# A change to a kernel

A Trainium2 kernel in raw Bass. Each change is traced through the code before it is run; then its result is given, and at the end why.

## The inputs

From the reference program:

~~~python
D_MODEL = 2048
BATCH = 1
SEQ = 256
DEPTH = 1
HEAD_DIM = 128
N_ATTN_HEADS = 8
ATTN_WIDTH = N_ATTN_HEADS * HEAD_DIM
N_CONV_GROUPS = 8
CONV_CH = N_CONV_GROUPS * HEAD_DIM
MIX_WIDTH = ATTN_WIDTH + CONV_CH
IN_COLS = 3 * ATTN_WIDTH + 2 * CONV_CH
CONV_K = 31
MOBA_BLOCK = 256
MOBA_TOPK = 3
Q_CHUNK = 128
D_FF = -(-8 * D_MODEL // (3 * 256)) * 256
N_MOD = 6
RMS_EPS = 1e-6
LN_EPS = 1e-5
NEG_INF = -1e30
CTX_LEN = 256
GRID_W = 64
N_MIXERS = 3
MIXER_NA = 0
MIXER_GMLP = 1
MIXER_CONV = 2
NA_HEADS = 16
HEAD_DIM_2 = D_MODEL // NA_HEADS
WIN_H = 8
WIN_W = 16
QROWS = 2
GM_WIDTH = 2 * D_MODEL
GM_GROUPS = 16
GM_GROUP_DIM = GM_WIDTH // GM_GROUPS
GM_CHUNK = 128
FFN_DIM = 5504
EPS = 1e-6
_drawn_inputs = setup_inputs
def setup_inputs(seed=0):
    out = dict(first_inputs(seed))
    for name, value in second_inputs(seed + 1).items():
        if name != "x":
            out[name + "_2"] = value
    return out
def setup_inputs(seed=0):
    import zlib
    import numpy as np
    out = dict(_drawn_inputs(seed))
    spreads = {}
    factors = {'mix_pre_g': 8.0,
     'mix_post_g': 8.0,
     'conv_b': 5.942,
     'conv_ln_g': 8.0,
     'conv_ln_b': 8.0,
     'ffn_pre_g': 7.252,
     'ffn_post_g': 8.0,
     'norm_mix_g_2': 8.0,
     'b_ada_2': 3.362,
     'na_q_g_2': 8.0,
     'na_k_g_2': 8.0,
     'na_rpb_2': 8.0,
     'ffn_conv_b_2': 42.974,
     'norm_ffn_g_2': 8.0}
    for name, (base, spread) in spreads.items():
        noise = np.random.default_rng([zlib.crc32(name.encode()), seed]).standard_normal(out[name].shape)
        drawn = base * np.exp(spread * noise) if base else spread * noise
        out[name] = __import__('jax').numpy.asarray(drawn.astype(out[name].dtype))
    for name, factor in factors.items():
        out[name] = (out[name] * factor).astype(out[name].dtype)
    return out
~~~

## The kernel

This version passes the check below. Parts that the changes do not touch are left out, as marked.

~~~python
from contextlib import ExitStack
import concourse.bass as bass
from concourse import mybir
F32 = mybir.dt.float32
F32R = mybir.dt.float32r
ALU = mybir.AluOpType
ACT = mybir.ActivationFunctionType
AX = mybir.AxisListType.X
P = 128
D = 2048
KD = D // P
SEQ = 256
NT = SEQ // P
HD = 128
C = 512
GH = C // HD
TILE = 1024
RING = 4
CT = KD * C // TILE
H1 = 8
TAPS = 31
# ... lines 22 to 26 left out
GRID = 64
ROWS = SEQ // GRID
RPB_H, RPB_W = 15, 31
DR = 2 * ROWS - 1
LANES = 2 * GRID
NEG = -1e30
SCALE = float(HD) ** -0.5
RMS_EPS = 1e-6
LN_EPS = 1e-5
T_AG = 0
T_QKV1 = T_AG + 4 * CT
# ... lines 38 to 45 left out
UNITS = 2 * KD
def program(nc, ins, out):
    ctx = ExitStack()
    with ctx:
        names = [0]
        base = -(-nc.sbuf_base // 64) * 64
        def at(name, shape, offset, dt=F32):
            return nc.alloc_sbuf_tensor_at(name, shape, dt, offset=base + offset)
        KB = 1024
        x = at("x", [P, NT, D], 0)
        tmp = at("tmp", [P, D], 16 * KB)
# ... lines 57 to 62 left out
        junk = at("junk", [P, D], 40 * KB)
        raw = at("raw", [P, RING, TILE], 56 * KB)
        w_hi = at("w_hi", [P, RING, TILE], 72 * KB, F32R)
        w_lo = at("w_lo", [P, RING, TILE], 88 * KB, F32R)
        ada = at("ada", [P, 2, TILE], 104 * KB)
        start = [at(f"start{n}", [P, 2, TILE], a * KB) for n, a in enumerate((16, 104, 136, 144))]
        acc0 = at("acc0", [P, D], 112 * KB)
        acc1 = at("acc1", [P, D], 120 * KB)
        ff = at("ff", [P, 48, SEQ], 128 * KB)
        hc_hi = at("hc_hi", [P, KD, SEQ], 144 * KB, F32R)
        hc_lo = at("hc_lo", [P, KD, SEQ], 160 * KB, F32R)
        PADT = TAPS - 1 + SEQ
        u_pad = at("u_pad", [P, H1, PADT], 144 * KB)
        causal = at("causal", [P, NT, SEQ], 154 * KB)
        cvec = at("cvec", [P, 24 + H1 * TAPS], 156 * KB)
        mean1 = at("mean1", [P, P], 158 * KB)
        rstd_ln = at("rstd_ln", [P, SEQ], 159 * KB)
        st_vec = at("st_vec", [112, P], 128 * KB)
# ... lines 81 to 87 stand in the diff
        v_n = at("v_n", [P, 2 * NT, C], E + 12 * KB)
        p_t = at("p_t", [P, 2, C], E + 20 * KB)
        bias_t = at("bias_t", [P, 2, SEQ], E + 24 * KB)
# ... lines 91 to 97 stand in the diff
        gate_t = at("gate_t", [P, GH, SEQ], E + 12 * KB)
        f_hi = at("f_hi", [P, 2, SEQ], E + 16 * KB, F32R)
        f_lo = at("f_lo", [P, 2, SEQ], E + 18 * KB, F32R)
# ... lines 101 to 109 left out
        qg = at("qg", [P, HD], S0 + 3040)
        kg = at("kg", [P, HD], S0 + 3552)
# ... lines 112 to 115 left out
        assert base + S0 + 5024 <= nc.sbuf_usable_end
        ps = ctx.enter_context(nc.psum_tensor("ps", [P, 8, C], F32))
        table_d = nc.dram_tensor("rpb_table", (H2 * DR, GRID, LANES), F32, kind="Internal").ap()
        skew_d = nc.dram_tensor("rpb_skewed", (GRID, H2 * DR, GRID), F32, kind="Internal").ap()
        TABLE_PARTS = 8
        TABLE_ROWS = H2 * DR // TABLE_PARTS
        TABLE_DMAS = H2 + 2 * TABLE_PARTS + 1
        def sem(name):
            return ctx.enter_context(nc.semaphore(name))
        raw_landed = [sem(f"raw_landed{i}") for i in range(RING)]
        hi_ready = sem("hi_ready")
        lo_ready = sem("lo_ready")
# ... lines 128 to 135 left out
        small_landed = sem("small_landed")
# ... lines 137 to 149 left out
        xn_ready = sem("xn_ready")
        hhi_ready = sem("hhi_ready")
        hlo_ready = sem("hlo_ready")
# ... lines 153 to 159 stand in the diff
        dev_ready = sem("dev_ready")
        sq_ready = sem("sq_ready")
        sq_read = sem("sq_read")
# ... lines 163 to 188 left out
        USE2 = {"a1": 0, "q1": 1, "qkv2": 3}
        F_OUT1, F_DOWN1 = 0, KD
        F_OUT2 = F_DOWN1 + FF1 // P
# ... lines 192 to 199 stand in the diff
            return (ff[:, H1 + c, :], u_pad[:, c, tap:tap + SEQ],
                    cvec[:, 3 * H1 + c * TAPS + tap:3 * H1 + c * TAPS + tap + 1])
        def prob_of(u, nkt):
            return prob_1[:, u % 4, :] if nkt == NT else prob[:, u % 2, :]
        HALVES = 2
        HK = KD // HALVES
        BLOCKS = KD // 2
        HOPS = 2 * KD
        HTILES = 3 * HK // 2
        START_TILES = HALVES * HTILES
        EARLY_UNITS = 2 * UNITS - 7 * CT
        block = ctx.enter_context(nc.Block())
        @block.sync
        def _(sp):
            def tile_cols(T, j, w, j2, col, width=C):
                s = j % RING
                dst = raw[:, s, 0:2 * width].rearrange("p (k n) -> p k n", k=2)
                src = w.rearrange("(k p) n -> p k n", p=P)[:, 2 * j2:2 * j2 + 2, bass.ds(col, width)]
                sp.wait_ge(lo_ready, T + j + 1)
                sp.dma_start(dst, src).then_inc(raw_landed[s], 16)
            def tile_rows(T, j, w, row):
                s = j % RING
                src = w[bass.ds(row, P), j % 2 * TILE:(j % 2 + 1) * TILE]
                sp.wait_ge(lo_ready, T + j + 1)
                sp.dma_start(raw[:, s, :], src).then_inc(raw_landed[s], 16)
            def unit(w, sec, n, row, half):
                src = w[bass.ds(row, P), sec * D + half * TILE:sec * D + (half + 1) * TILE]
                sp.wait_ge(ada_used, n + 1)
                sp.dma_start(ada[:, half, :], src).then_inc(ada_landed[half], 16)
            def bias_row(n, which, b, sec):
                acc = (acc0, acc1, tmp)[which]
                sp.wait_ge(acc_clear, n)
                sp.dma_start(acc[0:1, :], b[0:1, sec * D:(sec + 1) * D]).then_inc(acc_bias[which], 16)
            w_in, w_out1, w_gate, w_up1, w_down1 = (ins[k][0] for k in ("w_in", "w_out", "w_gate", "w_up", "w_down"))
            w_qkv, w_o2, w_up2, w_down2 = (ins[k][0] for k in ("na_w_qkv_2", "na_w_o_2", "ffn_w_up_2", "ffn_w_down_2"))
            ada1, ada2 = ins["ada_w"][0], ins["w_ada_2"][0]
            b1, b2 = ins["ada_b"], ins["b_ada_2"]
            bias_row(1, 1, b1, 0)
            bias_row(2, 0, b1, 1)
            def ag_col(i, g):
                return (3 + g) * H1 * HD + C * i
            sp.wait_ge(vec_landed, 16 * 7)
            def start_tile(n):
                tile_cols(T_AG, n, w_in, n // 3, ag_col(*((0, 0), (0, 1), (1, 0))[n % 3]))
            for s in range(HALVES):
                for p_ in range(BLOCKS * s, BLOCKS * (s + 1)):
                    q = p_ % BLOCKS
                    if q == BLOCKS - 1:
                        for n in range(RING):
                            start_tile(HTILES * s + n)
                    for sec in range(2):
# ... lines 251 to 253 left out
                        src = ada1[2 * q * P:2 * (q + 1) * P, sec * D + s * TILE:sec * D + (s + 1) * TILE]
                        sp.dma_start(start[slot][:, :, :], src.rearrange("(k p) n -> p k n", p=P))\
                            .then_inc(start_landed[slot], 16)
                    if s and 1 <= q <= RING:
                        start_tile(HTILES * s - RING + q - 1)
                for n in range(RING, 2 * RING):
                    start_tile(HTILES * s + n)
            def qkv1(i, j):
                tile_cols(T_QKV1 + 3 * CT * i, j, w_in, j % CT, j // CT * H1 * HD + C * i)
            def mixer_unit(n):
                unit(ada1, 2 + n // UNITS, UNITS * 2 + n, n % UNITS // 2 * P, n % 2)
            bias_row(3, 0, b1, 2)
            bias_row(4, 1, b1, 3)
            sp.wait_ge(start_step, HALVES * HOPS)
            for n in range(EARLY_UNITS):
                mixer_unit(n)
                if n % 2:
                    start_tile(START_TILES - RING + n // 2)
            for j in range(3):
                tile_cols(T_AG, START_TILES + j, w_in, j, ag_col(1, 1))
            for n in range(CT):
                if n + 3 < CT:
                    tile_cols(T_AG, START_TILES + n + 3, w_in, n + 3, ag_col(1, 1))
                else:
                    qkv1(0, n + 3 - CT)
                mixer_unit(EARLY_UNITS + n)
            for i in range(2):
                for n in range(3 * CT):
# ... lines 282 to 288 left out
                    mixer_unit(EARLY_UNITS + CT + 3 * CT * i + n)
            def rows_pairs(T0, w, pairs, per_pair=0, sec=0, n0=0, ada_w=None, start=0):
                with sp.Fori(start, pairs) as i:
# ... lines 292 to 321 left out
            def ff1_loop(start, end, w, sec, n0):
                with sp.Fori(start, end) as i:
# ... lines 324 to 345 left out
            def qkv2(i, j):
                tile_cols(T_QKV2 + i * (3 * CT), j, w_qkv, j % CT, i * C + j // CT * D)
# ... lines 348 to 363 left out
            with sp.Fori(1, 3) as i:
# ... lines 365 to 402 left out
        def _(pool):
# ... lines 404 to 412 left out
            pool.affine_select(out=ident[:, :], in_=ident[:, :], compare_op=ALU.not_equal, fill=1.0, base=0,
                               pattern=[[-1, P]], channel_multiplier=1).then_inc(const_ready, 1)
            pool.memset(mean1[:, :], 1.0 / (H1 * HD)).then_inc(const_ready, 1)
# ... lines 416 to 438 stand in the diff
            lo_dr, lane = RPB_H // 2 - (ROWS - 1), GRID - 1 - RPB_W // 2
            for h in range(H2):
                pool.dma_start(tab[h * DR:(h + 1) * DR, lane:lane + RPB_W],
# ... lines 442 to 448 left out
            for n in range(TABLE_PARTS):
                src = bass.AP(table_d.tensor, n * TABLE_ROWS * GRID * LANES + GRID - 1,
                              [[LANES - 1, GRID], [GRID * LANES, TABLE_ROWS], [1, GRID]])
                pool.dma_start(skew_s[:, n * TABLE_ROWS:(n + 1) * TABLE_ROWS, :], src).then_inc(table_landed, 16)
# ... lines 453 to 463 left out
            def unit_bias(i, u):
                c = u % 2
                pool.wait_ge(max_ready, i * PER_GROUP + (UNITS1 + u - 1))
                for r in range(2):
                    src = skew_d[:, bass.ds(i * (GH * DR) + (u // 2 * DR + ROWS - 1 - 2 * c - r), ROWS), :]
                    pool.dma_start(bias_t[r * GRID:(r + 1) * GRID, c, :],
                                   src.rearrange("p a b -> p (a b)")).then_inc(bias_landed[c], 16)
            with pool.Fori(0, 4) as i:
# ... lines 472 to 474 left out
        def _(act):
# ... lines 476 to 480 left out
            def hi(T, j):
                s = j % RING
                act.wait_ge(raw_landed[s], T * (16 // RING) + 16 * (j // RING + 1))
                act.wait_ge(tile_used, T + j + 1)
                act.activation(w_hi[:, s, :], raw[:, s, :], ACT.Copy).then_inc(hi_ready, 1)
            def chunk_wait(T, j):
                act.wait_ge(tile_used, T + (j + RING))
            act.wait_ge(const_ready, 1)
            rows = ("c", "c_2", "c_ctx_2", "mix_pre_g", "ffn_pre_g", "norm_mix_g_2", "norm_ffn_g_2")
            for n, name in enumerate(rows):
                v = ins[name]
# ... lines 492 to 505 stand in the diff
            act.wait_ge(tr_done[1], 1)
            act.activation(cvec[:, :], ps[:, 7, 0:24 + H1 * TAPS], ACT.Copy).then_inc(tr_free[1], 1)
            act.wait_ge(tr_done[0], 2)
            act.activation(fcw[:, 0:3, :], ps[:, 6, 0:258].rearrange("p (t r) -> p t r", t=3), ACT.Copy).then_inc(tr_free[0], 1)
            act.wait_ge(tr_done[1], 2)
            act.activation(fcw[:, 3, :], ps[:, 7, 0:86], ACT.Copy).then_inc(tr_free[1], 1)
            link(act.activation(stat[:, 63:64], ones[:, 0:1], ACT.Copy))
            def row_squares(n, src, hold=None):
                if hold is not None:
                    act.wait_ge(*hold)
                act.activation(junk[:, :], src, ACT.Square, accum_out=stat[:, 32 + n % 4:33 + n % 4]).then_inc(ss_ready, 1)
                act.wait_ge(ss_ready, n + 1)
                act.activation(stat[:, 36 + n % 4:37 + n % 4], stat[:, 32 + n % 4:33 + n % 4], ACT.Sqrt,
                               scale=1.0 / D, bias=eps_rms[:, :]).then_inc(std_ready, 1)
            def modulated(n0, m_, e, idx):
                for o in range(NT):
# ... lines 522 to 526 left out
                    for k in range(4):
                        kk = 4 * e + k
                        s = act.activation(h_f[:, o, k * P:(k + 1) * P], ps[:, 6 + t, k * P:(k + 1) * P], ACT.Identity,
                                           scale=cols[:, idx, kk:kk + 1], bias=cols[:, idx + 1, kk:kk + 1])
# ... lines 531 to 541 left out
            for s in range(HALVES):
                for n in range(RING):
                    hi(T_AG, HTILES * s + n)
                for e in (2 * s, 2 * s + 1):
                    modulated(0, M["start"] + 1 + s, e, 0)
                for n in range(RING, HTILES):
                    hi(T_AG, HTILES * s + n)
            for j in range(3):
                hi(T_AG, START_TILES + j)
            def sigmoid_of_g(tiles):
                chunk_wait(T_AG, tiles)
# ... lines 553 to 575 stand in the diff
            for n in range(CT):
                if n == 4:
                    act.dma_start(post1[:, :], ins["mix_post_g"][0:1, :].to_broadcast([P, D])).then_inc(post_landed, 16)
# ... lines 579 to 585 stand in the diff
                    act.wait_ge(max_ready, U + (u + 1))
                    act.activation(prob_of(u, nkt), prob_of(u, nkt), ACT.Exp,
                                   bias=stat[:, u % 2:u % 2 + 1], accum_out=stat[:, 4 + u % 2:5 + u % 2]).then_inc(exp_ready, 1)
                def out_of(u):
                    act.wait_ge(o_done, U + (u + 1))
                    act.activation(ff[:, head(u // 2), u % 2 * P:(u % 2 + 1) * P],
                                   ps[:, 2 + u % 2, 0:P].unsqueeze(1), ACT.Copy).then_inc(o_used, 1)
                exp(0)
                for u in range(PER_GROUP):
# ... lines 595 to 597 left out
                    act.wait_ge(tr_done[u % 2], Mb + (u // 2 + 1))
                    act.activation(p_t[:, u % 2, 0:nkt * P], ps[:, 6 + u % 2, 0:nkt * P], ACT.Copy).then_inc(tr_free[u % 2], 1)
                    if u >= 1:
# ... lines 601 to 609 stand in the diff
                def evacuate(dst, b):
                    for t in range(NT):
                        s = act.activation(dst[:, t, :], ps[:, 2 * b + t, :], ACT.Copy)
                    s.then_inc(pair_free[b], 1)
                def evacuate_columns(dst, pair):
                    for b in range(2):
                        s = act.activation(dst[:, 2 * b:2 * b + 2, 0:SEQ],
                                           ps[:, 2 * pair + b, :].rearrange("p (g n) -> p g n", g=2), ACT.Copy)
                    s.then_inc(pair_free[pair], 1)
# ... lines 619 to 647 stand in the diff
                for g in range(H1):
                    act.activation(ff[:, 8 + g, :], ff[:, 8 + g, :], ACT.Silu,
                                   scale=cvec[:, H1 + g:H1 + g + 1], bias=cvec[:, 2 * H1 + g:2 * H1 + g + 1])\
                        .then_inc(silu_done, 1)
                act.wait_ge(silu_done, H1)
            def stage_hi(F, k, src):
                act.activation(f_hi[:, k % 2, :], src, ACT.Copy).then_inc(fhi_ready, 1)
            def rows_phase(T0, F0, K, after_first=lambda: None):
                def one_k(k):
                    return ff[:, bass.ds(k, 1), :].rearrange("p o n -> p (o n)")
                act.wait_ge(tile_used, T0 + RING)
                stage_hi(F0, 0, one_k(0))
                after_first()
                with act.Fori(0, K // 2 - 1) as i:
# ... lines 662 to 678 left out
            def y_squares(n, Tend):
                act.wait_ge(tile_used, Tend + RING)
# ... lines 681 to 697 left out
            act.dma_start(post2[:, :], ins["ffn_post_g"][0:1, :].to_broadcast([P, D])).then_inc(post_landed, 16)
            with act.Fori(0, NCH - 1) as i:
# ... lines 700 to 709 left out
            for t in range(NT):
                act.dma_start(ctx_n[t][:, :], ins["ctx_2"][0, t * P:(t + 1) * P, :]).then_inc(ctx_landed, 16)
# ... lines 712 to 717 left out
            def qkv2(i, following):
# ... lines 719 to 721 left out
                def squares(b, n):
# ... lines 723 to 725 left out
                    act.activation(stat[:, 16:24], stat[:, 8:16], ACT.Sqrt, scale=1.0 / HD,
                                   bias=eps_rms[:, :]).then_inc(head_std, 1)
                def transposed(dst, m_, at_):
                    for b in range(2):
                        act.wait_ge(tr_done[b], m_ + 1)
                        act.activation(dst[:, 2 * b:2 * b + 2, at_:at_ + SEQ],
                                       ps[:, 6 + b, :].rearrange("p (g n) -> p g n", g=2), ACT.Copy).then_inc(tr_free[b], 1)
# ... lines 733 to 747 left out
                for half, b in ((0, 2), (1, 0)):
                    for t in range(NT):
                        s = act.activation(v_n[:, NT * half + t, :], ps[:, 2 * b + t, :], ACT.Copy)
# ... lines 751 to 753 left out
            with act.Fori(0, 3) as i:
# ... lines 755 to 760 left out
            def middle_tap(pair, col, groups):
                for b in range(2):
                    for g in range(2 * b, min(2 * b + 2, groups)):
                        act.activation(conv_t[:, g, :], ps[:, 2 * pair + b, g % 2 * SEQ:(g % 2 + 1) * SEQ], ACT.Identity,
                                       scale=fcw[:, 1, bass.ds(col + g, 1)],
# ... lines 766 to 780 left out
            with act.Fori(0, NCH - 1) as i:
# ... lines 782 to 794 left out
        def _(dve):
# ... lines 796 to 800 left out
            def lo(T, j):
                s = j % RING
                dve.wait_ge(hi_ready, T + (j + 1))
                dve.tensor_tensor(w_lo[:, s, :], raw[:, s, :], w_hi[:, s, :].bitcast(F32), ALU.subtract).then_inc(lo_ready, 1)
            def unit(n, k, half, vec, acc, then_ctx=None):
# ... lines 806 to 808 left out
                ins_ = dve.scalar_tensor_tensor(out=a, in0=ada[:, half, :], scalar=cact[:, bass.ds(k + vec * KD, 1)],
                                                in1=a, op0=ALU.mult, op1=ALU.add)
                if then_ctx is not None:
                    a2 = then_ctx[:, half * TILE:(half + 1) * TILE]
                    ins_ = dve.scalar_tensor_tensor(out=a2, in0=ada[:, half, :], scalar=cact[:, bass.ds(k + 2 * KD, 1)],
                                                    in1=a2, op0=ALU.mult, op1=ALU.add)
# ... lines 815 to 821 left out
            def scale_cols(M_, idx, g):
                for b in range(2):
                    dve.wait_ge(tr_done[b], M_ + 1)
                    dve.scalar_tensor_tensor(out=cols[:, idx, 8 * b:8 * b + 8], in0=ps[:, 6 + b, 0:8], scalar=1.0,
                                             in1=vecs[:, g + 8 * b:g + 8 * b + 8], op0=ALU.add, op1=ALU.mult)\
                        .then_inc(tr_free[b], 1)
            def gate_rows(M_, post=None):
                for c in range(4):
                    b = c % 2
                    dve.wait_ge(tr_done[b], M_ + c // 2 + 1)
                    dst = acc0[:, c * C:(c + 1) * C]
                    if post is not None:
                        ins_ = dve.tensor_tensor(dst, ps[:, 6 + b, :], post[:, c * C:(c + 1) * C], ALU.mult)
                    else:
                        ins_ = dve.tensor_copy(dst, ps[:, 6 + b, :])
# ... lines 837 to 845 left out
            def split(n0, m_, e, hi_, lo_):
                for o in range(NT):
# ... lines 848 to 854 left out
                    dve.tensor_tensor(lo_[at_], f, hi_[at_].bitcast(F32), ALU.subtract).then_inc(hlo_ready, 1)
            def first_chunk(T, n0, m_, units, extra=lambda n: None):
                split(n0, m_, 0, h_hi, h_lo)
                for n in range(CT):
# ... lines 859 to 861 left out
                    lo(T, n + 3)
# ... lines 863 to 868 left out
            for s in range(HALVES):
                for o in range(HOPS * s, HOPS * (s + 1)):
# ... lines 871 to 873 left out
                        dve.wait_ge(start_landed[slot], 16 * (p_ // 2 + 1))
                    if o >= 2:
                        dve.wait_ge(start_step, o - 1)
# ... lines 877 to 886 stand in the diff
                dve.tensor_copy(cols[:, 1, ks], ps[:, 6, 0:HK]).then_inc(tr_free[0], 1)
                dve.wait_ge(tr_done[1], m_ + 1)
                dve.scalar_tensor_tensor(out=cols[:, 0, ks], in0=ps[:, 7, 0:HK], scalar=1.0,
                                         in1=vecs[:, 48 + HK * s:48 + HK * (s + 1)], op0=ALU.add, op1=ALU.mult)\
# ... lines 891 to 895 left out
            def conv_in(i, a, pair):
                dve.wait_ge(pair_free[1], i + 2)
                for t in range(NT):
                    s = dve.tensor_tensor(u_pad[:, i * GH + 2 * t:i * GH + 2 * t + 2, TAPS - 1:PADT],
                                          ps[:, a + t, :].rearrange("p (g n) -> p g n", g=2),
                                          nat_a[:, t, :].rearrange("p (g n) -> p g n", g=2), ALU.mult)
                s.then_inc(pair_free[pair], 1)
            def mixer_unit(n):
                unit(UNITS * 2 + n, n % UNITS // 2, n % 2, 0, (acc0, acc1)[n // UNITS])
# ... lines 905 to 912 stand in the diff
            conv_in(0, 0, 0)
            for n in range(CT):
                lo(T_AG, START_TILES + n + 3)
                mixer_unit(EARLY_UNITS + n)
            conv_in(1, 4, 2)
            def softmax(U, Mb, nkt, bias, landed, beside):
                def max_of(u):
# ... lines 920 to 929 left out
                    link(dve.scalar_tensor_tensor(out=pr[:, 0:SEQ], in0=ps[:, b, 0:SEQ], scalar=SCALE,
                                                  in1=bias[:, b, :], op0=ALU.mult, op1=ALU.add), off[0])
# ... lines 932 to 934 left out
                for u in range(PER_GROUP):
# ... lines 936 to 939 left out
                    link(dve.reciprocal(stat[:, 6 + b:7 + b], stat[:, 4 + b:5 + b]), off[0])
                    pr = prob_of(u, nkt)
                    dve.tensor_scalar(pr, pr, stat[:, 6 + b:7 + b], None, ALU.mult).then_inc(p_ready, 1)
# ... lines 943 to 949 stand in the diff
                    return
                taps_done[0] += 1
                tap, c = o // len(DVE_CONV), DVE_CONV[o % len(DVE_CONV)]
                dst, src, wv = conv_operands(c, tap)
                if tap == 0:
                    s = dve.tensor_scalar(dst, src, wv, cvec[:, c:c + 1], ALU.mult, ALU.add)
                else:
# ... lines 957 to 965 stand in the diff
                T = T_QKV1 + i * (3 * CT)
                for n in range(CT, 3 * CT):
                    if i == 1 and n == 2 * CT + 6:
                        dve.wait_ge(tr_done[0], M["ln"] + 1)
                        dve.tensor_tensor(cv, cv, ps[:, 6, 0:SEQ].unsqueeze(1).to_broadcast([P, H1, SEQ]), ALU.subtract)\
# ... lines 971 to 989 stand in the diff
            softmax(PER_GROUP, M["att1"], NT, causal, None, lambda u: None)
            def stage_lo(F, k, src):
                dve.wait_ge(fhi_ready, F + 1)
                dve.tensor_tensor(f_lo[:, k % 2, :], src, f_hi[:, k % 2, :].bitcast(F32), ALU.subtract).then_inc(flo_ready, 1)
            def rows_pair(T, F, k0, units, last=False):
                def one_k(k):
                    return ff[:, bass.ds(k, 1), :].rearrange("p o n -> p (o n)")
                lo(T, 3)
                units(0)
                stage_lo(F + 1, 1, one_k(k0 + 1))
                lo(T, 4)
                units(1)
                lo(T, 5)
# ... lines 1003 to 1005 left out
                lo(T, 6)
                units(3)
            def rows_first(F0):
                stage_lo(F0, 0, ff[:, 0, :])
# ... lines 1010 to 1014 left out
            with dve.Fori(0, KD // 2 - 1) as i:
# ... lines 1016 to 1020 left out
            def update(done, norm, n=0):
                for o in range(NT):
# ... lines 1023 to 1036 left out
                    for half in range(2):
                        xt = x[:, t, half * TILE:(half + 1) * TILE]
                        s = dve.tensor_tensor(xt, xt, scr[half][:, :], ALU.add)
# ... lines 1040 to 1045 left out
            def gate_up_1(start, end, units):
                with dve.Fori(start, end) as i:
                    T = T_FF1 + CT + i * (2 * CT)
                    for n in range(CT):
                        lo(T, n + 3)
                        units(i, n)
                    up_act(i)
                    for n in range(CT, 2 * CT):
                        lo(T, n + 3)
                        units(i, n)
            def up_act(i):
                dve.wait_ge(tile_used, T_FF1 + 2 * CT + RING + i * (2 * CT))
                dve.wait_ge(pair_free[0], i + (USE0["gate1"] + 2))
                for b in range(2):
                    s = dve.tensor_tensor(ff[:, bass.ds(i * GH + 2 * b, 2), :],
# ... lines 1061 to 1088 left out
            for n in range(CT):
                lo(T, n + 3)
# ... lines 1091 to 1094 left out
            with dve.Fori(0, 16) as i:
                rows_pair(T_DOWN1 + i * 4, F_DOWN1 + i * 2, i * 2,
                          lambda j: unit(i * 2 + (UNITS * 7 + j), i, j, 1, acc1, tmp) if j < 2 else None)
            with dve.Fori(16, FF1 // P // 2 - 1) as i:
# ... lines 1099 to 1118 left out
            def qkv2(i, following):
# ... lines 1120 to 1141 left out
                def steps_of(n0):
                    for n in range(n0, n0 + CT):
                        lo(T, n + 3)
                        u = n - CT
                        unit(i * 16 + (UNITS * 8 + u), i * 4 + u // 4, u % 2, 1, (acc0, acc1)[u // 2 % 2])
                head_norm(nat_a, 2, 0, qg)
                steps_of(CT)
                head_norm(nat_b, 0, 1, kg)
                dve.wait_ge(tr_done[1], i * 7 + (M["qkv2"] + 1))
                head_norm(nat_a, 1, 2, kg)
                steps_of(2 * CT)
                softmax(i * PER_GROUP + UNITS1, Mb + 3, 2 * NT, bias_t, i * (32 * GH),
                        lambda u: lo(T, 3 * CT + u + 3) if following else None)
                assert steps[0] - before == S
            with dve.Fori(0, 3) as i:
# ... lines 1157 to 1166 left out
            with dve.Fori(0, KD // 2 - 1) as i:
# ... lines 1168 to 1172 left out
            dve.wait_ge(tile_used, T_FF2 + RING)
# ... lines 1174 to 1181 left out
            def outer_taps(pair, done, col, groups, CV, bs=(0, 1)):
                for b in bs:
                    gs = range(2 * b, min(2 * b + 2, groups))
                    dve.wait_ge(cv_ready, CV + gs[-1] + 1)
                    for g in gs:
                        z = ps[:, 2 * pair + b, g % 2 * SEQ:(g % 2 + 1) * SEQ]
                        y = conv_t[:, g, 1:SEQ]
                        s = dve.scalar_tensor_tensor(out=y, in0=z[:, 0:SEQ - 1], scalar=fcw[:, 0, bass.ds(col + g, 1)],
                                                     in1=y, op0=ALU.mult, op1=ALU.add)
                    link(s, off[0])
                    for g in gs:
                        z = ps[:, 2 * pair + b, g % 2 * SEQ:(g % 2 + 1) * SEQ]
                        y = conv_t[:, g, 0:SEQ - 1]
                        s = dve.scalar_tensor_tensor(out=y, in0=z[:, 1:SEQ], scalar=fcw[:, 2, bass.ds(col + g, 1)],
                                                     in1=y, op0=ALU.mult, op1=ALU.add)
# ... lines 1197 to 1200 left out
                dve.tensor_copy(stat[:, 62:63], stat[:, 63:64]).then_inc(pair_free[pair], 1)
            def times_gate(i, groups):
                for b in range(2):
                    n = min(2, groups - 2 * b)
                    dve.wait_ge(sig_ready, i * 2 + (b + 1))
                    dve.tensor_tensor(ff[:, bass.ds(i * GH + 2 * b, n), :], conv_t[:, 2 * b:2 * b + n, :],
                                      gate_t[:, 2 * b:2 * b + n, :], ALU.mult).then_inc(ff_ready, 1)
            def gate_up_2(start, end, units):
                S = 4
                with dve.Fori(start, end) as i:
# ... lines 1211 to 1213 left out
                    for n in range(CT, 2 * CT):
                        lo(T, n + 3)
# ... lines 1216 to 1218 left out
                    for n in range(2 * CT, 3 * CT):
                        lo(T, n + 3)
# ... lines 1221 to 1225 left out
                    assert steps[0] - before == S
# ... lines 1227 to 1237 left out
            for n in range(CT, 2 * CT):
                lo(T, n + 3)
# ... lines 1240 to 1246 left out
            with dve.Fori(0, K // 2 - 1) as i:
                rows_pair(T_DOWN2 + i * 4, F_DOWN2 + i * 2, i * 2, none)
            i = K // 2 - 1
            lo(T_DOWN2 + 4 * i, 3)
            stage_lo(F_DOWN2 + 2 * i + 1, 1, ff[:, 2 * i + 1, :])
            lo(T_DOWN2 + 4 * i, 4)
            lo(T_DOWN2 + 4 * i, 5)
            stage_lo(F_DOWN2 + 2 * i + 2, 0, ff[:, 2 * i + 2, :])
            dve.wait_ge(tile_used, T_END + RING)
            update(3 * NT, False)
        @block.tensor
        def _(pe):
# ... lines 1259 to 1265 stand in the diff
                if not (isinstance(m_, int) and m_ == 0):
                    pe.wait_ge(tr_free[b], m_)
            def chunk_tile(T, j0, j, targets, width=C):
                s = (j0 + j) % RING
                pe.wait_ge(lo_ready, T + (j0 + j + 1 + RING))
                for (hi_, lo_, pair, use) in targets:
                    if j == 0:
                        pe.wait_ge(pair_free[pair], use + 1)
                    for kk in range(2):
                        k = 2 * j + kk
                        wh = w_hi[:, s, kk * width:(kk + 1) * width]
                        wl = w_lo[:, s, kk * width:(kk + 1) * width]
                        for t in range(NT):
                            o = ps[:, 2 * pair + t, 0:width]
# ... lines 1280 to 1289 left out
            def columns_tile(T, j0, j, pair, use, width=C):
                s = (j0 + j) % RING
                pe.wait_ge(lo_ready, T + (j0 + j + 1 + RING))
                if j == 0:
                    pe.wait_ge(pair_free[pair], use + 1)
                for kk in range(2):
                    k = 2 * j + kk
                    for g in range(width // P):
                        o = ps[:, 2 * pair + g // 2, g % 2 * SEQ:(g % 2 + 1) * SEQ]
                        a = slice(kk * width + g * P, kk * width + (g + 1) * P)
                        pe.matmul(o, w_hi[:, s, a], h_hi[:, k, :], start=(k == 0 and g % 2 == 0), stop=False)
                        pe.matmul(o, w_hi[:, s, a], h_lo[:, k, :], start=False, stop=False)
                        mm = pe.matmul(o, w_lo[:, s, a], h_hi[:, k, :], start=False,
                                       stop=(k == KD - 1 and (g % 2 == 1 or g == width // P - 1)))
                mm.then_inc(tile_used, 1)
            def columns_chunk(T, j0, pair, use, width=C):
                for j in range(CT):
                    columns_tile(T, j0, j, pair, use, width)
            def to_columns(src, m_, groups=GH):
                for b in range(2):
                    bank_free(b, m_)
                    for g in range(2 * b, min(2 * b + 2, groups)):
                        for t in range(NT):
                            mm = pe.transpose(ps[:, 6 + b, (g % 2 * NT + t) * P:(g % 2 * NT + t + 1) * P],
                                              src[:, t, g * P:(g + 1) * P], ident[:, :])
# ... lines 1315 to 1329 left out
            def scaled_rows(src, slot, m_, e, xn):
                for o in range(NT):
# ... lines 1332 to 1334 left out
                    for k in range(4):
                        kk = 4 * e + k
                        mm = pe.matmul(ps[:, 6 + t, k * P:(k + 1) * P], src(t)[:, kk * P:(kk + 1) * P],
# ... lines 1338 to 1355 left out
            pe.wait_ge(small_landed, 16 * 8)
            pe.transpose(ps[:, 7, 0:24], st_c24[:, :], ident[0:24, 0:24])
            for g in range(H1):
                mm = pe.transpose(ps[:, 7, 24 + g * TAPS:24 + (g + 1) * TAPS], st_cw[:, g * P:(g + 1) * P],
                                  ident[0:TAPS, 0:TAPS])
            mm.then_inc(tr_done[1], 1)
            bank_free(0, 1)
            for t in range(3):
                mm = pe.transpose(ps[:, 6, t * 86:(t + 1) * 86], st_fc[:, t, :], ident[0:86, 0:86])
            mm.then_inc(tr_done[0], 1)
            bank_free(1, 1)
            pe.transpose(ps[:, 7, 0:86], st_fc[:, 3, :], ident[0:86, 0:86]).then_inc(tr_done[1], 1)
            for s in range(HALVES):
                m_ = M["start"] + 3 * s
                pe.wait_ge(start_step, HOPS * (s + 1))
# ... lines 1371 to 1378 left out
                for n in range(HTILES):
# ... lines 1380 to 1382 left out
                    columns_tile(T_AG, HTILES * s + n - j, j, n % 3, 0)
            columns_chunk(T_AG, START_TILES, 1, 1)
            def attention(U, Mb, nkt, first, beside):
# ... lines 1386 to 1389 left out
                def values(u):
# ... lines 1391 to 1393 left out
                    for k in range(nkt):
                        mm = pe.matmul(ps[:, 2 + u % 2, 0:P], v_n[:, k, u // 2 * HD:(u // 2 + 1) * HD],
# ... lines 1396 to 1417 left out
            columns_chunk(T_QKV1, 0, 2, USE2["q1"])
            for i in range(2):
                T = T_QKV1 + i * (3 * CT)
# ... lines 1421 to 1427 stand in the diff
                        mm.then_inc(tr_done[0], 1)
                def qkv_written():
                    pe.wait_ge(pair_free[2], i + (USE2["q1"] + 2))
# ... lines 1431 to 1440 left out
            for g in range(H1):
                mm = pe.matmul(ps[:, 7, 0:SEQ], mean1[:, :], tmp[:, g * SEQ:(g + 1) * SEQ], start=(g == 0), stop=(g == H1 - 1))
# ... lines 1443 to 1446 left out
            def row_tile(T, k, F, first, last):
                pe.wait_ge(flo_ready, F + 1)
                for half in range(2):
                    s = (2 * k + half) % RING
                    pe.wait_ge(lo_ready, T + (half + 1 + RING))
                    for t in range(NT):
                        a = slice(t * P, (t + 1) * P)
                        for c in range(2):
                            o = ps[:, 4 * t + 2 * half + c, :]
                            wh, wl = w_hi[:, s, c * C:(c + 1) * C], w_lo[:, s, c * C:(c + 1) * C]
# ... lines 1457 to 1460 left out
            def rows_phase(T0, F0, K, m_, uses):
                for b in range(2):
                    pe.wait_ge(tr_free[b], m_)
                for p_, u in enumerate(uses):
# ... lines 1465 to 1467 left out
                with pe.Fori(1, (K - 1) // 2) as i:
# ... lines 1469 to 1477 left out
            def gate_up_1(start_, end):
                with pe.Fori(start_, end) as i:
# ... lines 1480 to 1521 left out
            with pe.Fori(0, 3) as i:
# ... lines 1523 to 1531 left out
            for start_, end in ((0, 4), (4, NCH - 2)):
                with pe.Fori(start_, end) as i:
# ... lines 1534 to 1546 left out
_INS = ["x", "c", "ada_w", "ada_b", "mix_pre_g", "mix_post_g", "w_in", "conv_w", "conv_b", "conv_ln_g", "conv_ln_b",
        "w_out", "ffn_pre_g", "ffn_post_g", "w_gate", "w_up", "w_down", "c_2", "ctx_2", "c_ctx_2", "norm_mix_g_2",
        "norm_ffn_g_2", "w_ada_2", "b_ada_2", "na_w_qkv_2", "na_q_g_2", "na_k_g_2", "na_rpb_2", "na_w_o_2",
        "ffn_w_up_2", "ffn_conv_w_2", "ffn_conv_b_2", "ffn_w_down_2"]
def kernel(**inputs):
# ... lines 1552 to 1555 left out
    arrays, ins = {}, {}
    for name in _INS:
        a = np.ascontiguousarray(inputs[name])
        arrays[f"in_{name}"] = a
        ins[name] = nc.dram_tensor(f"in_{name}", a.shape, mybir.dt.from_np(a.dtype), kind="ExternalInput").ap()
# ... lines 1561 to 1564 left out
~~~

## The check

Each version is built for the chip and then run in the instruction-level simulator with its race detector on. The run must end, and the outputs must be finite and agree with the reference within bounds. A version can fail by a data race, a semaphore race, a deadlock, NaN or inf, wrong values, a read of memory that it has not written, or a refusal by the build. The simulator fills memory that was never written with NaN and refuses most reads of bytes that still belong to an earlier tile.

## Change 1, to the kernel above

~~~diff
--- before.py
+++ after.py
@@ -81,7 +81,7 @@
         st_c24 = at("st_c24", [24, P], 128 * KB + 512)
         st_cw = at("st_cw", [TAPS, H1 * P], 129 * KB)
         st_fc = at("st_fc", [86, 4, P], 133 * KB)
-        taps = at("taps", [P, 6, SEQ], 170 * KB)
+        taps = at("taps", [P, 2, 4, SEQ], 168 * KB)
         E = 176 * KB
         q_t = at("q_t", [P, GH, SEQ], E)
         k_t = at("k_t", [P, GH, 2 * SEQ], E + 4 * KB)
@@ -91,7 +91,7 @@
         diag = at("diag", [P, 4, P], E + 24 * KB)
         ctx_n = [at("ctx_n0", [P, D], E + 8 * KB), at("ctx_n1", [P, D], E - 4 * KB)]
         scr = [at("scr0", [P, TILE], E + 4 * KB), at("scr1", [P, TILE], E + 20 * KB)]
-        post1 = at("post1", [P, D], 162 * KB)
+        post1 = at("post1", [P, D], 160 * KB)
         post2 = at("post2", [P, D], E + 8 * KB)
         sig = at("sig", [P, NT, C], E)
         conv_t = at("conv_t", [P, GH, SEQ], E + 8 * KB)
@@ -153,7 +153,7 @@
         sig_ready = sem("sig_ready")
         conv_step = sem("conv_step")
         conv_prod = sem("conv_prod")
-        conv_pool = sem("conv_pool")
+        conv_add = sem("conv_add")
         std_ready = sem("std_ready")
         head_ss = sem("head_ss")
         head_std = sem("head_std")
@@ -192,8 +192,10 @@
         F_DOWN2 = F_OUT2 + KD
         UNITS1 = 16
         PER_GROUP = 2 * GH
-        CONV_PRODUCTS = [(tap, pair) for tap in range(TAPS) for pair in range(2)] + [(tap, 2) for tap in range(TAPS)]
-        CONV_SUMS = 3 * (TAPS - 1)
+        CONV_ROUNDS = [(tap, 0, 4) for tap in range(TAPS)] + [(tap, 4, 6) for tap in range(TAPS)]
+        CONV_ADDS = 2 * (TAPS - 1)
+        def conv_rounds(step):
+            return 1 + step % 2
         DVE_CONV = (6, 7)
         DVE_CONV_OPS = len(DVE_CONV) * TAPS
         def conv_operands(c, tap):
@@ -416,23 +418,16 @@
             link(pool.memset(causal[:, :, :], 0.0))
             pool.affine_select(out=causal[:, :, :], in_=causal[:, :, :], compare_op=ALU.is_ge, fill=NEG, base=0,
                                pattern=[[P, NT], [-1, SEQ]], channel_multiplier=1).then_inc(const_ready, 1)
-            for j in range(START_TILES):
-                pool.wait_ge(hi_ready, T_AG + j + 1)
-                pool.tensor_tensor(w_lo[:, j % RING, :], raw[:, j % RING, :], w_hi[:, j % RING, :].bitcast(F32),
-                                   ALU.subtract).then_inc(lo_ready, 1)
+            for n, name in enumerate(("conv_b", "conv_ln_g", "conv_ln_b")):
+                pool.dma_start(st_c24[H1 * n:H1 * (n + 1), :], ins[name].rearrange("a (r n) -> (a r) n", n=P))\
+                    .then_inc(small_landed, 16)
+            pool.dma_start(st_cw[:, :], ins["conv_w"][0]).then_inc(small_landed, 16)
+            pool.dma_start(st_fc[:, 0:3, :], ins["ffn_conv_w_2"][0].rearrange("t (r n) -> r t n", n=P)).then_inc(small_landed, 16)
+            pool.dma_start(st_fc[:, 3, :], ins["ffn_conv_b_2"][0].rearrange("(r n) -> r n", n=P)).then_inc(small_landed, 16)
+            pool.dma_start(qg[:, :], ins["na_q_g_2"][0:1, :].to_broadcast([P, HD])).then_inc(small_landed, 16)
+            pool.dma_start(kg[:, :], ins["na_k_g_2"][0:1, :].to_broadcast([P, HD])).then_inc(small_landed, 16)
             pool.wait_ge(start_step, HALVES * HOPS)
             pool.memset(u_pad[:, :, 0:TAPS - 1], 0.0).then_inc(const_ready, 1)
-            def add_product(a, r, pair, ahead, behind):
-                dst = ff[:, H1 + 2 * pair:H1 + 2 * pair + 2, :]
-                pool.wait_ge(conv_prod, a + (ahead + 1))
-                pool.wait_ge(conv_pool, a + (3 - behind))
-                pool.tensor_tensor(dst, dst, taps[:, 2 * (r % 3):2 * (r % 3) + 2, :], ALU.add).then_inc(conv_pool, 1)
-            with pool.Fori(0, 2 * (TAPS - 1) // 6) as i:
-                for r in range(6):
-                    add_product(i * 6 + r, r, r % 2, 2, 2)
-            with pool.Fori(2 * (TAPS - 1) // 3, CONV_SUMS // 3) as i:
-                for r in range(3):
-                    add_product(i * 3 + r, r, 2, 3, 1)
             pool.wait_ge(x_ready, NT)
             link(pool.memset(tab[:, :], 0.0))
             rpb = ins["na_rpb_2"][0]
@@ -492,14 +487,6 @@
                 v = v.rearrange("(r n) -> r n", n=P) if len(v.shape) == 1 else v.rearrange("a (r n) -> (a r) n", n=P)
                 act.dma_start(st_vec[KD * n:KD * (n + 1), :], v).then_inc(vec_landed, 16)
             act.dma_start(x[:, :, :], ins["x"][0].rearrange("(t p) d -> p t d", p=P)).then_inc(x_landed, 16)
-            for n, name in enumerate(("conv_b", "conv_ln_g", "conv_ln_b")):
-                act.dma_start(st_c24[H1 * n:H1 * (n + 1), :], ins[name].rearrange("a (r n) -> (a r) n", n=P))\
-                    .then_inc(small_landed, 16)
-            act.dma_start(st_cw[:, :], ins["conv_w"][0]).then_inc(small_landed, 16)
-            act.dma_start(st_fc[:, 0:3, :], ins["ffn_conv_w_2"][0].rearrange("t (r n) -> r t n", n=P)).then_inc(small_landed, 16)
-            act.dma_start(st_fc[:, 3, :], ins["ffn_conv_b_2"][0].rearrange("(r n) -> r n", n=P)).then_inc(small_landed, 16)
-            act.dma_start(qg[:, :], ins["na_q_g_2"][0:1, :].to_broadcast([P, HD])).then_inc(small_landed, 16)
-            act.dma_start(kg[:, :], ins["na_k_g_2"][0:1, :].to_broadcast([P, HD])).then_inc(small_landed, 16)
             act.wait_ge(tr_done[0], 1)
             act.activation(cact[:, :], ps[:, 6, 0:48], ACT.Silu).then_inc(cact_ready, 1)
             act.activation(vecs[:, :], ps[:, 6, 0:112], ACT.Copy).then_inc(tr_free[0], 1)
@@ -553,23 +540,23 @@
                 for t in range(NT):
                     s = act.activation(nat_a[:, t, :], ps[:, 2 + t, :], ACT.Sigmoid)
                 s.then_inc(pair_free[1], 1)
-            products = [0, 0]
+            rounds = [0, 0]
             def conv_products(times):
                 for _ in range(times):
-                    if products[0] == len(CONV_PRODUCTS):
+                    if rounds[0] == len(CONV_ROUNDS):
                         return
-                    tap, pair = CONV_PRODUCTS[products[0]]
-                    a = products[1]
-                    products[0] += 1
-                    products[1] += tap > 0
-                    if tap and a >= 3:
-                        act.wait_ge(conv_pool, a)
-                    for c in (2 * pair, 2 * pair + 1):
+                    tap, c0, c1 = CONV_ROUNDS[rounds[0]]
+                    a = rounds[1]
+                    rounds[0] += 1
+                    rounds[1] += tap > 0
+                    if tap and a >= 2:
+                        act.wait_ge(conv_add, a - 1)
+                    for c in range(c0, c1):
                         dst, src, wv = conv_operands(c, tap)
                         if tap == 0:
                             s = act.activation(dst, src, ACT.Identity, scale=wv, bias=cvec[:, c:c + 1])
                         else:
-                            s = act.activation(taps[:, a % 3 * 2 + c % 2, :], src, ACT.Copy, scale=wv)
+                            s = act.activation(taps[:, a % 2, c - c0, :], src, ACT.Copy, scale=wv)
                     s.then_inc(conv_prod, 1)
             sigmoid_of_g(START_TILES)
             act.wait_ge(const_ready, 5)
@@ -579,7 +566,7 @@
                     act.wait_ge(pair_free[0], 2)
                 hi(T_AG, START_TILES + n + 3)
                 if n > 4:
-                    conv_products(2)
+                    conv_products(1)
             sigmoid_of_g(START_TILES + CT)
             def attention(U, Mb, nkt, head, beside):
                 def exp(u):
@@ -601,9 +588,8 @@
                         out_of(u - 1)
                 out_of(PER_GROUP - 1)
             for n in range(CT):
-                conv_products(1)
                 hi(T_QKV1, n + 3)
-                conv_products(1)
+                conv_products(conv_rounds(n))
             act.wait_ge(pair_free[2], 2)
             for i in range(2):
                 T = T_QKV1 + i * (3 * CT)
@@ -619,29 +605,27 @@
                 chunk_wait(T, CT)
                 evacuate_columns(q_t, 2)
                 for n in range(CT, 2 * CT):
-                    conv_products(1)
                     hi(T, n + 3)
-                    conv_products(1)
+                    conv_products(conv_rounds(n))
                 chunk_wait(T, 2 * CT)
                 evacuate_columns(k_t, 0)
                 for n in range(2 * CT, 3 * CT):
                     if i == 1 and n == 3 * CT - 1:
                         act.wait_ge(dev_ready, 1)
                         act.activation(tmp[:, :], ff[:, 8:16, :].rearrange("p g n -> p (g n)"), ACT.Square).then_inc(sq_ready, 1)
-                    conv_products(1)
                     hi(T, n + 3)
-                    conv_products(1)
+                    conv_products(conv_rounds(n))
                 chunk_wait(T, 3 * CT)
                 evacuate(v_n, 1)
                 def beside_first(u):
                     hi(T, 3 * CT + u + 3)
-                    conv_products(2)
+                    conv_products(conv_rounds(u))
                 if i == 0:
                     attention(0, M["att1a"], NT, lambda h: slice(h, h + 1), beside_first)
                     continue
                 act.wait_ge(tr_done[1], M["ln"] + 1)
                 act.activation(rstd_ln[:, :], ps[:, 7, 0:SEQ], ACT.Sqrt, bias=eps_ln[:, :]).then_inc(tr_free[1], 1)
-                assert products[0] == len(CONV_PRODUCTS)
+                assert rounds[0] == len(CONV_ROUNDS)
                 attention(PER_GROUP, M["att1"], NT, lambda h: slice(GH + h, GH + h + 1), lambda u: None)
             def scaled_silu():
                 act.wait_ge(ln_ready, 1)
@@ -877,10 +861,16 @@
                     a = (acc1, acc0)[sec][:, s * TILE:(s + 1) * TILE]
                     dve.scalar_tensor_tensor(out=a, in0=start[slot][:, kt, :], scalar=cact[:, k:k + 1],
                                              in1=a, op0=ALU.mult, op1=ALU.add).then_inc(start_step, 1)
+                    if s and o % 2 and o - HOPS > 8 and o - HOPS < 8 + 2 * (HTILES - RING):
+                        lo(T_AG, RING + (o - HOPS - 9) // 2)
                 if s == 0:
                     dve.wait_ge(const_ready, 2)
                     make_diag(0, 1)
                     make_diag(1, 0)
+                if s:
+                    lo(T_AG, HTILES - 1)
+                for n in range(RING):
+                    lo(T_AG, HTILES * s + n)
                 m_ = M["start"] + 3 * s
                 ks = slice(HK * s, HK * (s + 1))
                 dve.wait_ge(tr_done[0], m_ + 1)
@@ -905,8 +895,8 @@
             dve.wait_ge(acc_bias[0], 32)
             dve.wait_ge(acc_bias[1], 32)
             for n in range(EARLY_UNITS):
+                lo(T_AG, START_TILES - HTILES + RING + n)
                 mixer_unit(n)
-            dve.wait_ge(lo_ready, START_TILES + RING)
             for j in range(3):
                 lo(T_AG, START_TILES + j)
             dve.wait_ge(start_step, HALVES * HOPS)
@@ -943,7 +933,22 @@
                     beside(u)
             off = [0]
             dve.wait_ge(const_ready, 5)
-            taps_done = [0]
+            taps_done = [0, 0, 0]
+            def conv_sums(times):
+                for _ in range(times):
+                    if taps_done[1] == len(CONV_ROUNDS):
+                        return
+                    tap, c0, c1 = CONV_ROUNDS[taps_done[1]]
+                    taps_done[1] += 1
+                    if tap == 0:
+                        continue
+                    a = taps_done[2]
+                    taps_done[2] += 1
+                    dve.wait_ge(conv_prod, taps_done[1])
+                    if a:
+                        dve.wait_ge(conv_add, a)
+                    dst = ff[:, H1 + c0:H1 + c1, :]
+                    dve.tensor_tensor(dst, dst, taps[:, a % 2, 0:c1 - c0, :], ALU.add).then_inc(conv_add, 1)
             def conv_taps():
                 o = taps_done[0]
                 if o == DVE_CONV_OPS:
@@ -957,9 +962,13 @@
                     dve.wait_ge(conv_step, o - len(DVE_CONV) + 1)
                     s = dve.scalar_tensor_tensor(out=dst, in0=src, scalar=wv, in1=dst, op0=ALU.mult, op1=ALU.add)
                 s.then_inc(conv_step, 1)
+            conv_sums(CT - 5)
             for n in range(CT):
                 lo(T_QKV1, n + 3)
                 mixer_unit(EARLY_UNITS + CT + n)
+                conv_sums(conv_rounds(n))
+                if n > 1:
+                    conv_taps()
             dve.wait_ge(pair_free[2], 2)
             cv = ff[:, H1:2 * H1, :]
             for i in range(2):
@@ -971,19 +980,21 @@
                             .then_inc(dev_ready, 1)
                         dve.wait_ge(dev_ready, 1)
                         dve.tensor_copy(stat[:, 62:63], ps[:, 6, 0:1]).then_inc(tr_free[0], 1)
-                    conv_taps()
                     lo(T, n + 3)
                     conv_taps()
                     mixer_unit(EARLY_UNITS + CT + 3 * CT * i + n)
+                    conv_sums(conv_rounds(n))
+                    conv_taps()
                 def beside(u):
                     lo(T, 3 * CT + u + 3)
+                    mixer_unit(EARLY_UNITS + 4 * CT + u)
+                    conv_sums(conv_rounds(u))
                     conv_taps()
-                    mixer_unit(EARLY_UNITS + 4 * CT + u)
                 if i == 0:
                     softmax(0, M["att1a"], NT, causal, None, beside)
                     dve.wait_ge(post_landed, 16)
                     gate_rows(M["a_g1"], post1)
-            assert taps_done[0] == DVE_CONV_OPS
+            assert taps_done == [DVE_CONV_OPS, len(CONV_ROUNDS), CONV_ADDS]
             dve.wait_ge(tr_free[1], M["ln"] + 1)
             link(dve.reciprocal(rstd_ln[:, :], rstd_ln[:, :]))
             dve.tensor_tensor(cv, cv, rstd_ln[:, :].unsqueeze(1).to_broadcast([P, H1, SEQ]), ALU.mult).then_inc(ln_ready, 1)
@@ -1259,7 +1270,6 @@
             pe.sem_inc(lo_ready, RING)
             pe.sem_inc(tile_used, RING)
             pe.sem_inc(ada_used, 2 + 2 * UNITS)
-            pe.sem_inc(conv_pool, 2)
             for s in pair_free:
                 pe.sem_inc(s, 1)
             def bank_free(b, m_):
@@ -1421,7 +1431,7 @@
                 def conv_mean():
                     if i == 1:
                         pe.wait_ge(conv_step, DVE_CONV_OPS)
-                        pe.wait_ge(conv_pool, 2 + CONV_SUMS)
+                        pe.wait_ge(conv_add, CONV_ADDS)
                         bank_free(0, M["ln"])
                         for g in range(H1):
                             mm = pe.matmul(ps[:, 6, 0:SEQ], mean1[:, :], ff[:, H1 + g, :], start=(g == 0), stop=(g == H1 - 1))
~~~

### Trace

1. The diff in order.
   - `taps` goes from 170 KB, 6 KB long, to 168 KB, 8 KB long. `post1` goes from 162 KB to 160 KB.
   - `conv_pool` becomes `conv_add`. `CONV_PRODUCTS` becomes `CONV_ROUNDS`, four channels wide and then two.
   - Pool loses its 24 `lo` subtractions (`hi_ready` wait, `lo_ready` increment) and the convolution additions. It gains the eight `small_landed` DMAs, which leave the Activation queue.
   - Activation writes products in rounds to `taps[:, a % 2, ...]`, waiting on `conv_add`.
   - DVE takes over `lo` for tiles of `T_AG` inside the start hops, between the halves and in the early units. It also gains `conv_sums`.
   - PE drops its initial increment of `conv_pool` and waits on `conv_add` before the mean.

2. Space. `taps` is 2*4*256*4 = 8192 bytes, 168 to 176 KB, ending where `E` begins. `post1` is 8 KB, 160 to 168 KB, and `rstd_ln` fills 159 to 160 KB. `u_pad` ends at 144 KB + 9152 bytes, below `causal`. The neighbours are disjoint.

3. Small DMAs. Three vectors, `conv_w`, two `ffn_conv` loads, `qg` and `kg` make eight increments of 16, which matches `pe.wait_ge(small_landed, 16 * 8)`. Destinations `st_c24`, `st_cw` and `st_fc` lie between 128.5 and 137 KB. `st_fc` is 4*128*4 = 2 KB, so it really ends at 135 KB, below `start2` at 136 KB. Plain copies are allowed from Pool.

4. Convolution counts. Rounds are 31 + 31 = 62 and additions 60 = `CONV_ADDS`. For a = 0 and 1 Activation writes slots 0 and 1 without a wait; for a = 2 it waits `conv_add` >= 1, so addition 0 has read slot 0. DVE waits `conv_prod` >= the round number, tap-0 rounds included, and `conv_add` >= a before it adds again to the same channels. The DVE skill page says program order alone does not make a read after a write safe, and this wait supplies it. The slot protocol closes.

5. Constants for the start phase. `KD` = 16, `CT` = 16*512/1024 = 8, `HK` = 8, `BLOCKS` = 8, `HOPS` = 32, `HTILES` = 12, `START_TILES` = 24, `EARLY_UNITS` = 64 - 56 = 8. PE adds `RING` = 4 to `lo_ready` at the beginning.

6. First half. DVE runs hops 0 to 31 with no `lo`, because the added line requires `s`. Then `lo(T_AG, HTILES * s + n)` gives tiles 0 to 3. SP loads tiles 0 to 3 at q = 7 on `lo_ready` >= 1 to 4, already met by PE's increment. Activation's `hi` of 0 to 3 needs `tile_used` >= 1 to 4, met likewise. After the four subtractions `lo_ready` is 8, and SP may load tiles 4 to 7, which wait for 5 to 8. The first half runs through on the printed lines.

7. Second half on DVE. The added line fires for odd o with `o - HOPS > 8` and `o - HOPS < 24`: values 9, 11, ..., 23. These are eight calls, tiles 4 + 0 = 4 up to 4 + 7 = 11. Tile 4's `lo` therefore stands behind hop 32 + 9, the tenth hop of the half.

8. Which data does that hop need? SP's block q issues two DMAs, one per `sec`, each holding two `kt` rows (`start[slot]` is [P, 2, TILE]). A hop consumes one `start[slot][:, kt, :]`. A block feeds four hops; 8 blocks give 32, matching `HOPS`. Blocks q = 0 and 1 feed hops 0 to 7 of the half, so hops 8 to 11 need block q = 2, and DVE waits on `start_landed[slot]` for it. The exact formula for `slot` is among the lines left out, but ten hops cannot be served by two blocks in any order.

9. Second half on SP. After the `sec` DMAs of block q the line is `if s and 1 <= q <= RING: start_tile(HTILES * s - RING + q - 1)`. At q = 1 this is tile 12 - 4 + 0 = 8. `tile_cols` issues `sp.wait_ge(lo_ready, T + j + 1)`, so it waits for `lo_ready` >= 9. Before the second half the value is 4 + 4 = 8. The ninth count must come from `lo(T_AG, 4)`.

10. Can anyone else supply the ninth count? Pool's loop that incremented `lo_ready` is removed. PE's `pe.sem_inc(lo_ready, RING)` is already counted. The remaining `lo` calls are all later in DVE's stream. So SP sits at q = 1 on `lo_ready` >= 9, while DVE sits at hop 8 of the half for the DMAs of block q = 2, which SP issues only after that wait. SP's stream is in order, so it cannot pass its wait. Before the change Pool subtracted tile 4 independently of the hops, which is what let SP continue.

11. Could DVE reach `lo(T_AG, 4)` before it needs block 2? The condition `o - HOPS > 8` excludes odd hops 1 to 7, and the `lo` follows the hop in the loop body. Hop 8 alone needs block 2. The cycle stands whatever the timing.

12. Another defect further on: after the hops, `if s: lo(T_AG, HTILES - 1)` repeats tile 11, already done at hop 23. It would rewrite `w_lo` slot 3 against PE's reads and read `raw` slot 3 against tile 15's DMA, released at `lo_ready` >= 16 by the first `lo(11)`. It would also push `lo_ready` one too high. It lies beyond the stall and cannot be reached.

13. Weighing. Layout, small loads and convolution slots close. The SP and DVE cycle over `lo_ready` >= 9 and block q = 2 is met on every schedule, before the duplicated subtraction. No earlier unordered access appears in the printed lines. The forecast is a hang in the second half of the start phase.

Verdict before the run: it deadlocks (chance of passing: 4 in 100).

### Result

The version deadlocked.

~~~text
DeadlockException: Deadlock detected!
simulate(): machine quiescent with 42 timeline(s) still parked — deadlock:
  core 0 I-173: parked on SemWait { wait: SyncWait { sync_type: semaphore, id: 105, ant_name: Some("lo_ready"), wait_mode: sem_ge_imm, wait_value: Some(9), wait_reg: None }, receive_overhead_ns: 0 }
  core 0 I-2486: parked on SemWait { wait: SyncWait { sync_type: semaphore, id: 113, ant_name: Some("start_step"), wait_mode: sem_ge_imm, wait_value: Some(64), wait_reg: None }, receive_overhead_ns: 35 }
  core 0 I-2771: parked on SemWait { wait: SyncWait { sync_type: semaphore, id: 100, ant_name: Some("raw_landed0"), wait_mode: sem_ge_imm, wait_value: Some(48), wait_reg: None }, receive_overhead_ns: 4 }
  core 0 I-4993: parked on SemWait { wait: SyncWait { sync_type: semaphore, id: 109, ant_name: Some("start_landed0"), wait_mode: sem_ge_imm, wait_value: Some(96), wait_reg: None }, receive_overhead_ns: 11 }
  core 0 I-8800: parked on SemWait { wait: SyncWait { sync_type: semaphore, id: 105, ant_name: Some("lo_ready"), wait_mode: sem_ge_imm, wait_value: Some(9), wait_reg: None }, receive_overhead_ns: 29 }
[cut]
~~~

## Trying a fix

Steps 7 to 11 found it: `I-173` is SP's wait for `lo_ready` 9, `I-4993` DVE's wait for block 10 on `start_landed0` 96. `lo(T_AG, 4)` must precede hop 8 of the half, so the schedule moves two hops earlier. Step 12's duplicate tile 11 goes too.

~~~diff
--- before.py
+++ after.py
@@ -862,12 +862,10 @@
                     dve.scalar_tensor_tensor(out=a, in0=start[slot][:, kt, :], scalar=cact[:, k:k + 1],
                                              in1=a, op0=ALU.mult, op1=ALU.add).then_inc(start_step, 1)
-                    if s and o % 2 and o - HOPS > 8 and o - HOPS < 8 + 2 * (HTILES - RING):
-                        lo(T_AG, RING + (o - HOPS - 9) // 2)
+                    if s and o % 2 and o - HOPS > 6 and o - HOPS < 6 + 2 * (HTILES - RING):
+                        lo(T_AG, RING + (o - HOPS - 7) // 2)
                 if s == 0:
                     dve.wait_ge(const_ready, 2)
                     make_diag(0, 1)
                     make_diag(1, 0)
-                if s:
-                    lo(T_AG, HTILES - 1)
                 for n in range(RING):
                     lo(T_AG, HTILES * s + n)
~~~

Tiles 4 to 11 now follow hops 7, 9, up to 21. Tiles 4 to 7 precede hops 8, 12, 16 and 20, which need the blocks behind SP's waits, and tile 11 precedes hop 28, which needs block 7. The 4 + 8 + 4 + 8 calls give `START_TILES` with none repeated. The remaining risk lies in the convolution rounds, now reached for the first time, and in left-out lines; the printed counts and waits there close. Chance of passing: 85 in 100.

The patched version passed the check.

The patched version passed in the simulator; it was not run on a chip. That bears out the two edits of the one hunk together, and the convolution rounds behind them; neither edit was tested alone. The patch cures the cycle and gives up nothing of the change: DVE still subtracts tiles 4 to 11 inside the hops. In the cause, giving `I-173` to SP is a reading, since `I-8800` parks on the same `lo_ready` 9 and PE needs that count for tile 4.

## Why change 1 failed

The DMA page of the Trainium skill says that a semaphore wait happens on the issuing sequencer before dispatch, so DMAs that stand behind an unmet wait in SP's stream do not start. Before the change Pool's loop subtracted these tiles independently of the hops, which protected SP.

A chip would hang too: the debugging page names unsatisfiable semaphore waits as a cause of hangs.

The trace in hindsight. The forecast was right. Steps 7 to 10 decided it, and step 10 named the cycle. Step 8 left the `slot` formula open, and its count of four hops per block does not need it. The second fault, step 12's repeated `lo(T_AG, HTILES - 1)`, is in the printed code. The patched version has no such repeat, because its hops 7 to 21 cover tiles 4 to 11 and the extra lines are gone. The effect of the repeat was not run.

To carry over. When an instruction whose semaphore increment another stream waits for moves into a loop fed by DMAs of that same stream, compare the trip that gives each count with the trip whose data stands behind the wait for it.
